# A change to a kernel

A Trainium2 kernel in raw Bass. Each change is traced through the code before it is run; then its result is given, and at the end why.

## The inputs

From the reference program:

~~~python
D_MODEL = 1024
BATCH = 1
SEQ = 512
DEPTH = 2
GRID_W = 64
CTX_LEN = 256
HEAD_DIM = 64
ROPE_THETA = 10000.0
Q_BLOCK = 128
EPS = 1e-6
GLA_HEADS = 4
GLA_DK = 32
GLA_DV = 64
GLA_WIDTH = GLA_HEADS * GLA_DV
GLA_GATE_RANK = 16
GLA_GATE_NORM = 16.0
GLA_CHUNK = 64
MLA_HEADS = 6
MLA_NOPE = 64
MLA_ROPE = 32
MLA_V = 64
MLA_Q_LORA = 256
MLA_KV_LORA = 256
MLA_WIDTH = MLA_HEADS * MLA_V
GQA_HEADS = 6
GQA_KV_HEADS = 2
GQA_GROUP = GQA_HEADS // GQA_KV_HEADS
GQA_WIDTH = GQA_HEADS * HEAD_DIM
D_MIX = GLA_WIDTH + MLA_WIDTH + GQA_WIDTH
GLA_COLS = (GLA_HEADS * GLA_DK, GLA_HEADS * GLA_DK, GLA_WIDTH, GLA_WIDTH, 2 * GLA_GATE_RANK)
MLA_COLS = (MLA_Q_LORA, MLA_KV_LORA, MLA_ROPE, MLA_WIDTH)
GQA_COLS = (GQA_HEADS * HEAD_DIM, GQA_KV_HEADS * HEAD_DIM, GQA_KV_HEADS * HEAD_DIM, GQA_WIDTH)
IN_COLS = GLA_COLS + MLA_COLS + GQA_COLS
D_IN = sum(IN_COLS)
kernel_name = 'hybrid_gla_mla_gqa_diffusion_trunk'
_drawn_inputs = setup_inputs
def setup_inputs(seed: int = 0) -> dict:
    key = jax.random.key(seed)
    ks = jax.random.split(key, 24)
    f32 = jnp.float32
    L = DEPTH
    def nrm(k, shape, s):
        return jax.random.normal(k, shape, f32) * s
    def gain(k, shape):
        return 1.0 + 0.02 * jax.random.normal(k, shape, f32)
    return {
        'x': nrm(ks[0], (BATCH, SEQ, D_MODEL), 1.0),
        'c': nrm(ks[1], (BATCH, D_MODEL), 1.0),
        'ctx': nrm(ks[2], (BATCH, CTX_LEN, D_MODEL), 1.0),
        'c_ctx': nrm(ks[3], (D_MODEL,), 1.0),
        'norm_w': gain(ks[4], (L, D_MODEL)),
        'w_mod': nrm(ks[5], (L, D_MODEL, 3 * D_MODEL), D_MODEL ** -0.5),
        'b_mod': nrm(ks[6], (L, 3 * D_MODEL), 0.01),
        'w_in': nrm(ks[7], (L, D_MODEL, D_IN), D_MODEL ** -0.5),
        'gla_w_a_fwd': nrm(ks[8], (L, GLA_GATE_RANK, GLA_HEADS * GLA_DK), GLA_GATE_RANK ** -0.5),
        'gla_b_a_fwd': nrm(ks[9], (L, GLA_HEADS * GLA_DK), 0.1),
        'gla_w_a_bwd': nrm(ks[10], (L, GLA_GATE_RANK, GLA_HEADS * GLA_DK), GLA_GATE_RANK ** -0.5),
        'gla_b_a_bwd': nrm(ks[11], (L, GLA_HEADS * GLA_DK), 0.1),
        'gla_norm_w': gain(ks[12], (L, GLA_DV)),
        'mla_q_norm_w': gain(ks[13], (L, MLA_Q_LORA)),
        'mla_w_uq': nrm(ks[14], (L, MLA_Q_LORA, MLA_HEADS * (MLA_NOPE + MLA_ROPE)), MLA_Q_LORA ** -0.5),
        'mla_kv_norm_w': gain(ks[15], (L, MLA_KV_LORA)),
        'mla_w_ukv': nrm(ks[16], (L, MLA_KV_LORA, MLA_HEADS * (MLA_NOPE + MLA_V)), MLA_KV_LORA ** -0.5),
        'gqa_q_norm_w': gain(ks[17], (L, HEAD_DIM)),
        'gqa_k_norm_w': gain(ks[18], (L, HEAD_DIM)),
        'w_out': nrm(ks[19], (L, D_MIX, D_MODEL), D_MIX ** -0.5),
        'final_norm_w': gain(ks[20], (D_MODEL,)),
    }
def setup_inputs(seed=0):
    import zlib
    import numpy as np
    out = dict(_drawn_inputs(seed))
    spreads = {}
    factors = {'norm_w': 4.242,
     'b_mod': 3.903,
     'gla_b_a_fwd': 3.726,
     'gla_b_a_bwd': 4.498,
     'gla_norm_w': 8.0,
     'mla_q_norm_w': 8.0,
     'mla_kv_norm_w': 8.0,
     'gqa_q_norm_w': 8.0,
     'gqa_k_norm_w': 8.0,
     'final_norm_w': 2.947}
    for name, (base, spread) in spreads.items():
        noise = np.random.default_rng([zlib.crc32(name.encode()), seed]).standard_normal(out[name].shape)
        drawn = base * np.exp(spread * noise) if base else spread * noise
        out[name] = jnp.asarray(drawn.astype(out[name].dtype))
    for name, factor in factors.items():
        out[name] = (out[name] * factor).astype(out[name].dtype)
    return out
~~~

## The kernel

This version passes the check below. Parts that the changes do not touch are left out, as marked.

~~~python
from contextlib import ExitStack
import numpy as np
import concourse.bass as bass
from concourse import mybir
ALU = mybir.AluOpType
ACT = mybir.ActivationFunctionType
F32 = mybir.dt.float32
F32R = mybir.dt.float32r
BF16 = mybir.dt.bfloat16
I32 = mybir.dt.int32
AX = mybir.AxisListType.X
P = 128
DEPTH = 2
D = 1024
KD = D // P
NC_TOK, NL_TOK = 256, 512
T = NC_TOK + NL_TOK
TILES = T // P
CTX, LAT = (0, NC_TOK), (NC_TOK, NL_TOK)
# ... lines 20 to 22 left out
MLA_H, NOPE, ROPE, LORA = 6, 64, 32, 256
# ... lines 24 to 26 left out
GLA_Q, GLA_K, GLA_V, GLA_Z, GLA_A = 0, 128, 256, 512, 768
MLA_CQ, MLA_CKV, MLA_KR, MLA_Z = 800, 1056, 1312, 1344
GQA_Q, GQA_K, GQA_V, GQA_Z = 1728, 2112, 2240, 2368
V_C, V_CC, V_NORM, V_BMOD, V_MQ, V_MKV, V_GBF, V_GBB, V_GN, V_QN, V_KN, V_ROWS = \
# ... lines 31 to 42 stand in the diff
        ("glaq", 2, GLA_Q), ("glak", 3, GLA_K), ("tok", 0, GLA_V), ("tok", 1, GLA_V + P), ("tok", 2, GQA_V),
        ("z0", 3, GLA_Z), ("z1", 0, GLA_Z + P), ("z2", 1, MLA_Z), ("z3", 2, MLA_Z + P), ("z4", 3, MLA_Z + 2 * P),
        ("z5", 0, GQA_Z), ("z6", 1, GQA_Z + P), ("z7", 2, GQA_Z + 2 * P))]
UNIT_OF = {name: u for u, (name, _, _) in reversed(list(enumerate(UNITS)))}
FIRST = ("small", "cq0", "cq1")
RING = 6
MAX_FROM = (3, 2)
def chunks_of(name, layer):
    query = name[0] == "z" or name in ("cq0", "cq1", "gq0", "gq1", "gq2", "glaq", "q")
    return [LAT] if layer == DEPTH - 1 and query else [CTX, LAT]
# ... lines 53 to 60 left out
def mod_of_head(l, h):
    if 1 <= h <= 4 and l + 1 < DEPTH:
        return "mod", l + 1, h - 1
    if h in (7, 8):
        return "mod", l, h - 3
# ... lines 66 to 78 stand in the diff
        seq += [mod_of_head(l, h) for h in range(12) if mod_of_head(l, h)]
        seq += [("out", l, b) for b in range(2)]
    return seq
W_SEQ = w_blocks()
# ... lines 83 to 85 left out
class Tally:
    def __init__(self, before=None):
        self.before = before
# ... lines 89 to 91 left out
    def sem(self, stage):
        if stage not in self.sems:
            self.sems[stage] = self.ctx.enter_context(self.nc.semaphore(stage))
            self.count[stage] = 0
        return self.sems[stage]
    def up(self, stage, *step, by=1):
        s = self.sem(stage)
        self.count[stage] += by
        self.mark[(stage, step)] = self.count[stage]
        return s, by
    def dma(self, stage, *step):
        return self.up(stage, *step, by=16)
    def at(self, stage, *step):
        return self.sem(stage), self.before.mark[(stage, step)] if self.before else 1
    def let_go(self, group, stage, *step):
        self.freed.setdefault(group, []).append((stage, step))
    def bank(self, group):
        return self.before.order.index(group) % RING if self.before else 0
def build(nc, tally, a, out):
    up, dma, at, let_go = tally.up, tally.dma, tally.at, tally.let_go
    with ExitStack() as ctx:
        tally.ctx, tally.nc = ctx, nc
        def sb(name, shape, dt=F32):
            return ctx.enter_context(nc.sbuf_tensor(name, shape, dt))
        def twice(name, shape):
            with nc.sbuf_tensor(name + "_parts", shape, F32R) as parts:
                pass
            return sb(name, shape), parts
        banks = [ctx.enter_context(nc.psum_tensor(f"bank{i}", [P, 512], F32)) for i in range(RING)]
        pv_banks = [ctx.enter_context(nc.psum_tensor(f"pv{i}", [P, 512], F32)) for i in range(2)]
        def ps(*group):
            return banks[tally.bank(group)]
# ... lines 124 to 130 stand in the diff
              for o in (3072, 2048)]
        qbd = [hA[:, 4096 + 512 * d:4608 + 512 * d].rearrange("p (h t) -> p h t", h=4) for d in range(2)]
        Sbd = [hA[:, 5120 + 512 * d:5632 + 512 * d].rearrange("p (c h v) -> p c h v", c=2, h=4)
               for d in range(2)]
        W, w_lo = twice("W", [P, 2, KD, 512])
        XA = sb("XA", [P, TILES * D])
        X = XA[:].rearrange("p (t n) -> p t n", t=TILES)
# ... lines 138 to 148 left out
        small = sb("small", [P, T])
        cqkv = sb("cqkv", [P, 4, T])
# ... lines 151 to 153 left out
        gqk, gqk_parts = twice("gqk", [P, 4, T])
        glav, glav_parts = twice("glav", [P, TILES, 256])
# ... lines 156 to 161 stand in the diff
                 for e, f in early]
        early_parts = [(gqk[:].rearrange("p f t -> p (f t)").rearrange("p (k n) -> p k n", k=6),
# ... lines 164 to 170 left out
        rt = sb("rt", [P, 2, 512])
        cumA = sb("cumA", [P, 2 * T])
# ... lines 173 to 183 stand in the diff
        sel = con[:, C_SEL:C_SEL + 256].rearrange("p (s n) -> p s n", s=2)
        mask = [con[:, c:c + P].bitcast(I32) for c in (C_MF, C_MB)]
# ... lines 186 to 190 left out
        vec = rt[0:V_ROWS, 0, 0:P]
        vt = sb("vt", [P, V_ROWS])
# ... lines 193 to 195 left out
        modc = sb("modc", [P, 16, 2])
        mA = sb("mA", [P, KD, 2])
        mB = sb("mB", [P, KD, 2])
# ... lines 199 to 203 left out
        ss4 = sb("ss4", [P, 2, 4])
# ... lines 205 to 210 stand in the diff
        y_hi, y_lo = (e[:].rearrange("p (k t) -> p k t", k=KD) for e in (y_hi, y_lo))
# ... lines 212 to 235 left out
            return pv_banks[0] if l == 0 and b < 4 else ps("mod", l, b)
# ... lines 237 to 248 left out
        def _(sp):
            def block_dma(i):
                kind, l, b = W_SEQ[i]
                if i >= 2:
                    sp.wait_ge(*at("filled", "block", i - 2))
                if i in AFTER_IN:
                    sp.wait_ge(*at("filled", "F", AFTER_IN[i], "z7", LAT))
# ... lines 256 to 276 stand in the diff
                if before is None and l:
                    sp.wait_ge(*at("filled", "block", IN_AFTER[l]))
                elif before is not None:
                    sp.wait_ge(*at(*unit_read(l, before)))
                src = a["w_in"][l].rearrange("(k p) n -> p k n", p=P)
# ... lines 282 to 311 stand in the diff
                    unit_dma(l, u)
# ... lines 313 to 315 left out
        def _(pool):
# ... lines 317 to 322 left out
            pool.wait_ge(*at("pool_init", "keep1"))
# ... lines 324 to 335 stand in the diff
                    pool.wait_ge(*at("filled", "ga", l - 1, 1, LAT))
                    pool.wait_ge(*at("filled", "sc", l - 1, heads[-1], 256, TILES - 1))
                pool.dma_start(wa[0:RANK, 0, :], a["gla_w_a_fwd"][l]).then_inc(*dma("wa_in", l))
                pool.dma_start(wa[RANK:2 * RANK, 1, :], a["gla_w_a_bwd"][l]).then_inc(*dma("wa_in", l))
# ... lines 340 to 353 stand in the diff
                    pool.tensor_copy(w[:, :, 3, :, 1 - h, :], w[:, :, 2, :, h, :]).then_inc(*up("swap_q", l))
                pool.wait_ge(*at("filled", "F", l, "z7", LAT))
                pool.memset(hA[:, 2048:4096], 0.0).then_inc(*up("bd_zero", l))
                def head_ones(b):
                    pool.wait_ge(*at("bd_zero", l))
                    pool.memset(kh[b][96:97, :], 1.0).then_inc(*up("kh_ones", l, b))
                    pool.wait_ge(*at("kr_rope", l))
                    pool.wait_ge(*at("kh_ones", l, b))
                    pool.tensor_copy(kh[b][64:96, :], small[64:96, :]).then_inc(*up("kh_rope", l, b))
# ... lines 363 to 374 left out
                pool.wait_ge(*at("round_k", l, 0))
# ... lines 376 to 385 stand in the diff
                    for s in range(2):
                        pool.dma_start(brow[s:s + 1, b, :], a["b_mod"][l:l + 1, 2048 + 512 * b:2560 + 512 * b])\
# ... lines 388 to 394 stand in the diff
                        pool.wait_ge(*at("k_pad", l, 0, 1))
# ... lines 396 to 419 left out
                if l < DEPTH - 1:
                    layer_weights(l + 1)
                    for t in range(2, TILES):
                        pool.wait_ge(*at("resid", l, t, 1))
                        pool.dma_start(x_dram[(t - 2) * P:(t - 1) * P, :], X[:, t, :]).then_inc(*dma("x_saved", l))
            for t in range(2, TILES):
                pool.wait_ge(*at("final", t))
                pool.dma_start(out[0, (t - 2) * P:(t - 1) * P, :], X[:, t, :]).then_inc(*dma("stored"))
# ... lines 428 to 433 stand in the diff
            def mod_rows(l, b):
                if b < 4:
                    act.wait_ge(*at("filled", "mod", l, b))
                    if (l, b) != (0, 0):
                        act.wait_ge(*at("filled", "modT", *((l, b - 1) if b else (l - 1, 3))))
                    act.activation(modrow, mod_bank(l, b)[:], ACT.Copy).then_inc(*up("modrow", l, b))
                    let_go(("mod", l, b), "modrow", l, b)
                else:
                    for s in range(2):
                        act.wait_ge(*at("filled", "gate", l, b - 4, s))
                        act.activation(gate[:, s, 512 * (b - 4):512 * (b - 3)], ps("gate", l, b - 4, s)[:],
                                       ACT.Copy).then_inc(*up("gate_row", l, b - 4, s))
                        let_go(("gate", l, b - 4, s), "gate_row", l, b - 4, s)
# ... lines 447 to 472 left out
            for l in range(DEPTH):
                if l:
# ... lines 475 to 481 stand in the diff
                        act.wait_ge(*at("filled", "block", IN_AFTER[l] + 1))
# ... lines 483 to 489 stand in the diff
                        act.activation(h_f32[:, k, c[0]:sum(c)], src, ACT.Identity, bias=mB[:, k, 1 - part:2 - part],
                                       scale=mA[:, k, 1 - part:2 - part]).then_inc(*up("h_f32", l, k, part))
                        let_go(("xT", l, k, part), "h_f32", l, k, part)
                def turned_copy(t):
                    act.wait_ge(*at("filled", "xr", t, 0))
                    act.activation(hT[:, 0:4, t * P:t * P + P], ps("xr", t, 0)[:].rearrange("p (k t) -> p k t", k=4),
                                   ACT.Copy).then_inc(*up("xr_act", t))
                    let_go(("xr", t, 0), "xr_act", t)
# ... lines 498 to 524 stand in the diff
                        unit_high(u)
                    if item in ("small", "glaq", "glak"):
                        for c in chunks_of(item, l):
                            act.wait_ge(*at("filled", "F", l, item, c))
                            dst = small[:] if item == "small" else glaqk[:, item == "glak", :]
                            act.activation(dst[:, c[0]:sum(c)], ps("F", l, item, c)[:, 0:c[1]], ACT.Copy)\
# ... lines 531 to 537 left out
                            act.activation(tz[:, zi % 2, 0:c[1]], ps("F", l, item, c)[:, 0:c[1]], ACT.Tanh,
                                           scale=0.5).then_inc(*up("ztanh", l, zi))
# ... lines 540 to 543 left out
                            act.activation(glav[:, t, :], ps("tok", l, t)[:, 0:256], ACT.Copy)\
# ... lines 545 to 550 left out
                                act.activation(kd[d][:, c[0]:sum(c)], ps("ga", l, d, c)[:, 0:c[1]], ACT.Abs,
                                               bias=vt[:, col:col + 1]).then_inc(*up("g_abs", l, d, c))
# ... lines 553 to 612 left out
                def head_in(h):
# ... lines 614 to 616 left out
                    for c in chunks_of("q", l):
                        act.wait_ge(*at("filled", "qp", l, h, c))
                        r = 64 if c == LAT else 96
                        act.activation(qh[b][0:r, c[0]:sum(c)], ps("qp", l, h, c)[0:r, 0:c[1]], ACT.Copy)\
# ... lines 621 to 637 stand in the diff
                        act.activation(k_twice[r][0:64, :], gqk[64 * r:64 * r + 64, 3, :], ACT.Copy)\
# ... lines 639 to 686 left out
                def neg_max(h):
# ... lines 688 to 694 stand in the diff
                round_q(0)
                for t in out_tiles(l):
                    o_out(t)
                slot = 0
                recips = [] if l == 0 else [(0, heads[-1], 256)]
                neg_max(0)
                for h in heads:
# ... lines 702 to 710 left out
                    for j, (q0, nq, kt) in enumerate(todo):
# ... lines 712 to 726 left out
                        if m and m[2] < 4 and j == MAX_FROM[l] - 2:
# ... lines 728 to 734 stand in the diff
                            act.wait_ge(*at("y_attn", l, MLA_H - 1, 256))
# ... lines 736 to 752 left out
        def _(dve):
            dve.wait_ge(*at("filled", "vec"))
            dve.tensor_copy(vt[:], ps("vec")[:, 0:V_ROWS]).then_inc(*up("vec_turned"))
# ... lines 756 to 761 left out
            dve.scalar_tensor_tensor(out=sc[:, :, 0:2].rearrange("p k s -> p s k"),
                                     in0=ct[:, 0, :].rearrange("p (s k) -> p s k", s=2), scalar=1.0,
                                     in1=vth[:, 0:16].rearrange("p (s k) -> p s k", s=2),
                                     op0=ALU.add, op1=ALU.mult).then_inc(*up("cond_silu"))
            def mod_cols(l, b):
                dve.wait_ge(*at("filled", "modT", l, b))
# ... lines 768 to 789 stand in the diff
                    dve.wait_ge(*at("filled", "out", l - 1, out_tiles(l - 1)[-1], 1))
# ... lines 791 to 800 stand in the diff
                dve.scalar_tensor_tensor(out=X[:, t, :], in0=X[:, t, :], scalar=rx[:, t:t + 1], in1=fnw,
                                         op0=ALU.mult, op1=ALU.mult).then_inc(*up("final", t))
# ... lines 803 to 807 left out
            for l in range(DEPTH):
                def split_hidden(k):
                    dve.wait_ge(*at("h_f32", l, k, 1))
                    dve.tensor_copy(h_hi[:, k, :], h_f32[:, k, :]).then_inc(*up("h_high", l, k))
                    dve.wait_ge(*at("h_high", l, k))
                    dve.tensor_tensor(h_lo[k], h_f32[:, k, :], h_hi[:, k, :].bitcast(F32), ALU.subtract)\
                        .then_inc(*up("h_split", l, k))
                def unit_low(u):
                    slot = UNITS[u][1]
                    dve.wait_ge(*at("w_high", l, u))
                    dve.tensor_tensor(w_unit_parts[:, 0, slot], w_units[:, 0, slot],
# ... lines 819 to 839 stand in the diff
                        unit_low(u)
                    if item == "small":
                        dve.wait_ge(*at("act_proj", l, "small", LAT))
# ... lines 843 to 856 left out
                            dve.tensor_copy(dst[:, c[0]:sum(c)], ps("F", l, item, c)[:, 0:c[1]])\
# ... lines 858 to 864 left out
                                                     in1=ps("F", l, item, c)[:, 0:c[1]], op0=ALU.add,
# ... lines 866 to 871 left out
                            src = ps("tok", l, t)[:, 256:384].rearrange("p (g v) -> p g v", g=2)
# ... lines 873 to 881 left out
                                dve.tensor_scalar(qd[d][:, c[0]:sum(c)], ps("ga", l, d, c)[:, 0:c[1]],
                                                  vt[:, col:col + 1], 0.0, ALU.add, ALU.min)\
# ... lines 884 to 1009 left out
                    p = ps("qp", l, h, LAT)
# ... lines 1011 to 1025 left out
                def low_parts(h):
                    g, lat = h - MLA_H, lat_of(l)
                    row = 64 * (g % 2)
# ... lines 1029 to 1035 stand in the diff
                                          rounded[64 * r:64 * r + 64, 1, :].bitcast(F32), ALU.subtract)\
# ... lines 1037 to 1087 left out
                    dve.tensor_tensor(modrow, ps("mod", l, b)[:], brow[:, b - 4, :], ALU.add)\
# ... lines 1089 to 1157 left out
        def _(pe):
            def open_(*group):
                tally.order.append(group)
                i = len(tally.order) - 1
                if tally.before and i >= RING:
                    for stage, step in tally.before.freed[tally.before.order[i - RING]]:
                        pe.wait_ge(*at(stage, *step))
                return banks[i % RING]
# ... lines 1166 to 1195 left out
            def mod_turn(l, b):
                if b < 4:
                    if l:
                        q = open_("modT", l, b)
                    else:
                        q = turned_bank(l, b)
                        if b:
                            pe.wait_ge(*at("mod_sum", l, b - 1))
                    pe.wait_ge(*at("modrow", l, b))
                    for f in range(4):
                        mm = pe.transpose(q[:, P * f:P * f + P], modrow[:, P * f:P * f + P], ident)
                    close(mm, "modT", l, b)
                else:
                    for s in range(2):
                        q = open_("gate", l, b - 4, s)
                        pe.wait_ge(*at("modrow_gate", l, b - 4))
                        close(pe.matmul(q[:], sel[:, s, :], modrow, start=True, stop=True), "gate", l, b - 4, s)
# ... lines 1213 to 1220 left out
            def unit_products(p, l, item, c, ks):
                slot = UNITS[UNIT_OF[item]][1]
                pe.wait_ge(*at("w_split", l, UNIT_OF[item]))
                high, low = (w_unit_parts[:, b, slot] for b in (1, 0))
                toks = slice(c[0], sum(c))
                for k in ks:
                    pe.wait_ge(*at("h_split", l, k))
                    pe.matmul(p[:, 0:c[1]], high[:, k, :], h_hi[:, k, toks], start=(k == 0), stop=False)
                    pe.matmul(p[:, 0:c[1]], low[:, k, :], h_hi[:, k, toks], start=False, stop=False)
# ... lines 1230 to 1248 stand in the diff
                        p = open_("xT", l, k, part)
# ... lines 1250 to 1349 left out
                def project_q(h):
# ... lines 1351 to 1355 left out
                    for c in chunks_of("q", l):
                        p = open_("qp", l, h, c)
                        for f in range(2):
                            mm = pe.matmul(p[:, 0:c[1]], wuq[:, f, h, :], cqkv[:, f, c[0]:sum(c)], start=(f == 0),
# ... lines 1360 to 1371 stand in the diff
                    return [(h, q0, t, half, min(nk, 384)) for q0, nq, nk in qbs(l)
# ... lines 1373 to 1388 left out
                def max_rows(h):
                    pe.wait_ge(*at("neg_max", l, h))
                    for q0, nq, nk in qbs(l):
# ... lines 1392 to 1406 stand in the diff
# ... lines 1407 to 1444 left out
                for h in heads:
# ... lines 1446 to 1455 left out
                    units = [(q0, nq, kt, nk // P) for q0, nq, nk in qbs(l) for kt in range(nk // P)]
# ... lines 1457 to 1463 stand in the diff
                                pe.wait_ge(*at("k_low", l, (h - MLA_H) // 3))
                                pe.wait_ge(*at("k_pad", l, 1, 1))
# ... lines 1466 to 1472 stand in the diff
                            pe.matmul(p[:, 0:nq], k_twice[g][:, keys], q_both[h % 2][:, queries], start=True,
# ... lines 1474 to 1561 left out
~~~

## The check

Each version is built for the chip and then run in the instruction-level simulator with its race detector on. The run must end, and the outputs must be finite and agree with the reference within bounds. A version can fail by a data race, a semaphore race, a deadlock, NaN or inf, wrong values, a read of memory that it has not written, or a refusal by the build. The simulator fills memory that was never written with NaN and refuses most reads of bytes that still belong to an earlier tile. The race detector takes semaphore waits and drains, with what follows from them, as order. Queue order serves between TensorE's matmuls and transposes, except in the row-tile case below; on another engine it does not order a compute instruction's write after an earlier compute instruction's read, whatever the distance. It also counts as data races, when nothing orders them, two engines on one PSUM bank and 32-partition quadrant, reads included; two matmuls from different row tiles of one tiling mode into one bank and quadrant; and two Pool instructions in which different Q7 cores both read or both write the same 16 partitions, the cores being counted from each operand's start partition. A wait on an engine's compute instruction covers its earlier compute instructions. Most reads of SBUF or PSUM bytes last written under another tensor's name are refused, padding included.

## Change 1, to the kernel above

~~~diff
--- before.py
+++ after.py
@@ -31,12 +31,12 @@
     0, 8, 16, 32, 80, 84, 88, 90, 92, 94, 96, 98
 C_ID, C_BLK, C_PERM, C_SEL, C_MF, C_MB, C_COSG, C_SING, C_TABM, C_BD, C_END = \
     0, 128, 256, 384, 640, 768, 896, 1408, 1920, 2432, 2436
-SEQ = ["small", "cq0", "cq1", "ga", "ckv0", "ga2", "ss0c", "ckv1", "ss0l", "gq0", "ss1c", "gq1", "ss1l",
+SEQ = ["small", "cq0", "cq1", "ckv0", "ss0c", "ckv1", "ss0l", "ga", "gq0", "ss1c", "ga2", "gq1", "ss1l",
        "gsq0c", "gq2", "gss0c", "gsq0l", "gk", "gss0l", "gsq1c", "glaq", "gss1c", "gsq1l", "glak", "glamul",
        "gss1l", "gsq2c", "tok0", "gss2c", "gsq2l", "tok1", "gss2l", "gsq3c", "tok2", "gss3c", "gsq3l", "tok3",
        "gss3l", "tok4", "kdT", "rope0", "tok5", "rope1", "z0", "rope2", "rope3", "z1", "z2", "z3", "ds0", "z4",
        "z5", "ds1", "z6", "z7"]
-UNITS = [("small", 0, ((0, GLA_A, 32), (32, GLA_A, 32), (64, MLA_KR, 32)))] + \
+UNITS = [("small", 0, ((0, GLA_A, 32), (64, MLA_KR, 32)))] + \
     [(name, slot, ((0, col, P),)) for name, slot, col in (
         ("cq0", 1, MLA_CQ), ("cq1", 2, MLA_CQ + P), ("ckv0", 3, MLA_CKV), ("ckv1", 0, MLA_CKV + P),
         ("gq0", 1, GQA_Q), ("gq1", 2, GQA_Q + P), ("gq2", 3, GQA_Q + 2 * P), ("gk", 1, GQA_K),
@@ -66,13 +66,15 @@
     return None
 def units_split_at(item):
     u = UNIT_OF.get("tok" if item == "tok0" else item)
-    return {None: [], 0: [], UNIT_OF["glak"]: [12, 13], UNIT_OF["tok"]: [14], UNIT_OF["z0"]: [15, 16]}.get(
+    return {None: [], 0: [], 1: [], UNIT_OF["glak"]: [12, 13], UNIT_OF["tok"]: [14], UNIT_OF["z0"]: [15, 16]}.get(
         u, [u + 2] if u is not None and u + 2 < len(UNITS) else [])
 def slot_before(u):
     return max((v for v in range(u) if UNITS[v][1] == UNITS[u][1]), default=None)
 def unit_read(l, u):
     name = UNITS[u][0]
     return ("filled", "tok", l, TILES - 1) if name == "tok" else ("filled", "F", l, name, LAT)
+def mod_column(b):
+    return 512 * b if b >= 4 else D * (b % 2) + 512 * (b // 2)
 def w_blocks():
     seq = []
     for l in range(DEPTH):
@@ -124,7 +126,6 @@
         hA, y_hi = twice("hA", [P, KD * T])
         hT = hA[:].rearrange("p (k t) -> p k t", k=KD)
         qh = [hA[:, 2 * i * T:(2 * i + 1) * T] for i in range(2)]
-        kh = [hA[:, (2 * i + 1) * T:(2 * i + 2) * T] for i in range(2)]
         prob = [hA[:, 3072 + 512 * i:3584 + 512 * i] for i in range(4)]
         rd, un = hA[:, 5120:5632], hA[:, 5632:6144]
         Ab = [[hA[:, o + 512 * d:o + 512 * d + 512].rearrange("p (h t) -> p h t", h=4) for d in range(2)]
@@ -156,6 +157,7 @@
         vg = sb("vg", [P, TILES, 2, 192])
         wuq, wuq_parts = twice("wuq", [P, 2, MLA_H, 128])
         wukv, wukv_parts = twice("wukv", [P, 2, MLA_H, 128])
+        w_kv = wukv[:].rearrange("p f h c -> p (f h c)").rearrange("p (f s h c) -> p f s h c", f=2, s=2, h=MLA_H)
         early = [[(gqk[:].rearrange("p f t -> p (f t)"), glaqk[:].rearrange("p f t -> p (f t)")),
                   (cqkv[:].rearrange("p f t -> p (f t)"), glav[:].rearrange("p t c -> p (t c)"))][i] for i in range(2)]
         early = [[(e[:, 512 * k:512 * k + 512] if k < 6 else f[:, 512 * (k - 6):512 * (k - 5)]) for k in range(KD)]
@@ -173,11 +175,11 @@
         cum = [cumA[:, d * T:(d + 1) * T] for d in range(2)]
         brow = cumA[:, 0:1024].rearrange("p (b n) -> p b n", b=2)
         modrow = cumA[:, 1024:1536]
-        w_units = W[:].rearrange("p a k n -> p (a k n)").rearrange("p (b s k n) -> p b s k n", b=2, s=4, k=KD)
-        w_unit_parts = w_lo[:].rearrange("p a k n -> p (a k n)").rearrange("p (b s k n) -> p b s k n", b=2, s=4, k=KD)
+        w_units = W[:].rearrange("p a k n -> p (a k n)").rearrange("p (b k s n) -> p b s k n", b=2, s=4, k=KD)
+        w_unit_parts = w_lo[:].rearrange("p a k n -> p (a k n)").rearrange("p (b k s n) -> p b s k n", b=2, s=4, k=KD)
         h_f32 = XA[:].rearrange("p (k t) -> p k t", k=KD)
         rounded = sb("rounded", [P, 2, T], F32R)
-        h_low = sb("h_low", [P, 5, T], F32R)
+        h_low_f32, h_low = twice("h_low", [P, 5, T])
         qr, kr = rounded[0:96, 0, :], rounded[0:96, 1, :]
         con = sb("con", [P, C_END])
         ident, blk, perm = con[:, C_ID:C_ID + P], con[:, C_BLK:C_BLK + P], con[:, C_PERM:C_PERM + P]
@@ -205,6 +207,7 @@
         mxp = sb("mxp", [P, TILES, 2])
         nmx = sb("nmx", [P, 2, TILES])
         x_dram = nc.dram_tensor("x_between_layers", [NL_TOK, D], F32, kind="Internal").ap()
+        kh = [hA[:, T:2 * T], h_low_f32[:, 0, :], hA[:, 3 * T:4 * T]]
         q_both, q_high = ([y_hi[:, (2 * i + o) * T:(2 * i + o + 1) * T] for i in range(2)] for o in range(2))
         k_twice, k_low = ([e[:].rearrange("p f h c -> p (f h c)")[:, o * T:(o + 1) * T]
                            for e in (wuq_parts, wukv_parts)] for o in range(2))
@@ -256,21 +259,15 @@
                 dst = W[:, i % 2]
                 stage = f"w_half{i % 2}"
                 src = a["w_mod" if kind == "mod" else "w_out"][l].rearrange("(k p) n -> p k n", p=P)
-                if kind == "mod" and b < 4:
-                    for half in range(2):
-                        sp.dma_start(dst[:, :, 256 * half:256 * half + 256],
-                                     src[:, :, D * half + 256 * b:D * half + 256 * b + 256]).then_inc(*dma(stage, i))
-                else:
-                    sp.dma_start(dst, src[:, :, 512 * b:512 * b + 512]).then_inc(*dma(stage, i))
+                c = mod_column(b) if kind == "mod" else 512 * b
+                sp.dma_start(dst, src[:, :, c:c + 512]).then_inc(*dma(stage, i))
             def early_mod_dma(b):
                 src = a["w_mod"][0].rearrange("(k p) n -> p k n", p=P)
                 if b >= 2:
                     sp.wait_ge(*at("filled", "mod", 0, b - 2))
-                for half in range(2):
-                    c = slice(D * half + 256 * b, D * half + 256 * b + 256)
-                    for part, ks in zip(early_parts[b % 2], (slice(0, 6), slice(6, KD))):
-                        sp.dma_start(part[:, :, 256 * half:256 * half + 256], src[:, ks, c])\
-                            .then_inc(*dma(f"w_early{b % 2}", b))
+                c = mod_column(b)
+                for part, ks in zip(early_parts[b % 2], (slice(0, 6), slice(6, KD))):
+                    sp.dma_start(part, src[:, ks, c:c + 512]).then_inc(*dma(f"w_early{b % 2}", b))
             def unit_dma(l, u):
                 name, slot, cols = UNITS[u]
                 before = slot_before(u)
@@ -282,30 +279,15 @@
                 for o, c, n in cols:
                     sp.dma_start(w_units[:, 0, slot, :, o:o + n], src[:, :, c:c + n])\
                         .then_inc(*dma(f"w_unit{slot}", l, u))
-            def rows(r, n, src):
-                sp.dma_start(vec[r:r + n, :], src).then_inc(*dma("vec_in"))
-            rows(V_C, 8, a["c"][0, :].rearrange("(k p) -> k p", p=P))
-            rows(V_CC, 8, a["c_ctx"].rearrange("(k p) -> k p", p=P))
-            rows(V_NORM, 16, a["norm_w"].rearrange("l (k p) -> (l k) p", p=P))
-            rows(V_BMOD, 48, a["b_mod"].rearrange("l (k p) -> (l k) p", p=P))
-            rows(V_MQ, 4, a["mla_q_norm_w"].rearrange("l (k p) -> (l k) p", p=P))
-            rows(V_MKV, 4, a["mla_kv_norm_w"].rearrange("l (k p) -> (l k) p", p=P))
-            rows(V_GBF, 2, a["gla_b_a_fwd"])
-            rows(V_GBB, 2, a["gla_b_a_bwd"])
-            for r, name in ((V_GN, "gla_norm_w"), (V_QN, "gqa_q_norm_w"), (V_KN, "gqa_k_norm_w")):
-                for half in range(2):
-                    sp.dma_start(vec[r:r + 2, half * 64:half * 64 + 64], a[name]).then_inc(*dma("vec_in"))
-            sp.dma_start(con[:, C_ID:C_ID + P], a["consts"][:, C_ID:C_ID + P]).then_inc(*dma("ident_in"))
             for t in range(TILES):
                 src = a["ctx"][0, t * P:(t + 1) * P, :] if t < 2 else a["x"][0, (t - 2) * P:(t - 1) * P, :]
                 sp.dma_start(X[:, t, :], src).then_inc(*dma(f"x_in{t}"))
-            unit_dma(0, 0)
             early_mod_dma(0)
-            unit_dma(0, 1)
-            unit_dma(0, 2)
-            for b in range(1, 4):
-                early_mod_dma(b)
-            unit_dma(0, 3)
+            early_mod_dma(1)
+            src = a["w_in"][0].rearrange("(k p) n -> p k n", p=P)
+            sp.dma_start(W[:, 0, :, P:4 * P], src[:, :, MLA_CQ:MLA_CQ + 3 * P]).then_inc(*dma("w_first", 0))
+            early_mod_dma(2)
+            early_mod_dma(3)
             sp.dma_start(con[:, P:C_END], a["consts"][:, P:C_END]).then_inc(*dma("con_in"))
             for l in range(DEPTH):
                 for u in range(0 if l else 4, len(UNITS)):
@@ -324,12 +306,12 @@
             pool.memset(keep[:, 0:T:CHUNK], 0.0).then_inc(*up("pool_init", "end"))
             def round_k(l, h):
                 pool.wait_ge(*at("k_in", l, h, LAT))
-                pool.wait_ge(*at("kh_rope", l, h % 2))
+                pool.wait_ge(*at("kh_rope", l, h % 3))
                 if h >= 1:
                     pool.wait_ge(*at("filled", "mx", l, h - 1, 256, TILES - 1, 1))
                 elif l:
                     pool.wait_ge(*at("filled", "out", l - 1, TILES - 1, 1))
-                pool.tensor_copy(kr, kh[h % 2][0:96, :]).then_inc(*up("round_k", l, h))
+                pool.tensor_copy(kr, kh[h % 3][0:96, :]).then_inc(*up("round_k", l, h))
             def layer_weights(l):
                 pool.wait_ge(*at("pool_init", "wa"))
                 if l:
@@ -340,14 +322,16 @@
                 for f in range(2):
                     pool.dma_start(wuq[:, f, :, 0:96], a["mla_w_uq"][l, f * P:(f + 1) * P, :].rearrange(
                         "p (h c) -> p h c", h=MLA_H)).then_inc(*dma("wu_in", l))
-                    pool.dma_start(wukv[:, f, :, :], a["mla_w_ukv"][l, f * P:(f + 1) * P, :].rearrange(
-                        "p (h c) -> p h c", h=MLA_H)).then_inc(*dma("wu_in", l))
+                    for half in range(2):
+                        pool.dma_start(w_kv[:, f, half], a["mla_w_ukv"][l, f * P:(f + 1) * P, :].rearrange(
+                            "p (h s c) -> p s h c", h=MLA_H, s=2)[:, half]).then_inc(*dma("wu_in", l))
             layer_weights(0)
             for l in range(DEPTH):
-                pool.wait_ge(*at("w_unit0", l, 0))
+                pool.wait_ge(*(at("w_unit0", l, 0) if l else at("w_small", 0)))
                 for h in range(2):
                     w = w_units[:, 0, 0].rearrange("p k (g b s j) -> p k g b s j", g=4, b=2, s=2)
                     pool.tensor_copy(w[:, :, 3, :, 1 - h, :], w[:, :, 2, :, h, :]).then_inc(*up("swap_kr", l))
+                pool.memset(w_units[:, 0, 0, :, 32:64], 0.0).then_inc(*up("swap_kr", l))
                 pool.wait_ge(*at("wu_in", l))
                 for h in range(2):
                     w = wuq[:].rearrange("p f h (g b s j) -> p (f h) g b s j", g=4, b=2, s=2)
@@ -376,10 +360,11 @@
                 pool.memset(vm[:, :, :, 64:128], 1.0).then_inc(*up("vm_ones", l))
                 pool.wait_ge(*at("vm_ones", l))
                 head_ones(1)
+                head_ones(2)
                 pool.wait_ge(*at("kd_exp", l, 1))
                 if l:
                     pool.wait_ge(*at("modrow_gate", l - 1, 1))
-                pool.wait_ge(*at("kh_rope", l, 1))
+                pool.wait_ge(*at("kh_rope", l, 2))
                 pool.memset(brow, 0.0).then_inc(*up("brow_zero", l))
                 pool.wait_ge(*at("brow_zero", l))
                 for b in range(2):
@@ -388,7 +373,7 @@
                             .then_inc(*dma("brow_in", l))
                 for h in heads[1:MLA_H]:
                     round_k(l, h)
-                pool.wait_ge(*at("filled", "kp", l, MLA_H - 1, LAT))
+                pool.wait_ge(*at("filled", "qp", l, MLA_H - 1, LAT))
                 pool.wait_ge(*at("round_k", l, MLA_H - 1))
                 for g in range(2):
                     if g:
@@ -428,6 +413,23 @@
             pool.wait_ge(*at("stored"))
         @block.scalar
         def _(act):
+            def rows(r, n, src):
+                act.dma_start(vec[r:r + n, :], src).then_inc(*dma("vec_in"))
+            rows(V_C, 8, a["c"][0, :].rearrange("(k p) -> k p", p=P))
+            rows(V_CC, 8, a["c_ctx"].rearrange("(k p) -> k p", p=P))
+            rows(V_NORM, 16, a["norm_w"].rearrange("l (k p) -> (l k) p", p=P))
+            rows(V_BMOD, 48, a["b_mod"].rearrange("l (k p) -> (l k) p", p=P))
+            rows(V_MQ, 4, a["mla_q_norm_w"].rearrange("l (k p) -> (l k) p", p=P))
+            rows(V_MKV, 4, a["mla_kv_norm_w"].rearrange("l (k p) -> (l k) p", p=P))
+            rows(V_GBF, 2, a["gla_b_a_fwd"])
+            rows(V_GBB, 2, a["gla_b_a_bwd"])
+            for r, name in ((V_GN, "gla_norm_w"), (V_QN, "gqa_q_norm_w"), (V_KN, "gqa_k_norm_w")):
+                for half in range(2):
+                    act.dma_start(vec[r:r + 2, half * 64:half * 64 + 64], a[name]).then_inc(*dma("vec_in"))
+            act.dma_start(con[:, C_ID:C_ID + P], a["consts"][:, C_ID:C_ID + P]).then_inc(*dma("ident_in"))
+            src = a["w_in"][0].rearrange("(k p) n -> p k n", p=P)
+            for o, c, n in UNITS[0][2]:
+                act.dma_start(w_units[:, 0, 0, :, o:o + n], src[:, :, c:c + n]).then_inc(*dma("w_small", 0))
             act.wait_ge(*at("vec_turned"))
             act.activation(ct[:, 0, :], vt[:, 0:16], ACT.Tanh, scale=0.5).then_inc(*up("cond_tanh"))
             act.preload_act_table_set("natural_log_exp_and_others")
@@ -475,7 +477,7 @@
                     x_rstd(l, list(range(TILES)))
                 def unit_high(u):
                     slot = UNITS[u][1]
-                    act.wait_ge(*at(f"w_unit{slot}", l, u))
+                    act.wait_ge(*(at("w_first" if u else "w_small", 0) if l == 0 and u < 4 else at(f"w_unit{slot}", l, u)))
                     if u == 0:
                         act.wait_ge(*at("swap_kr", l))
                     if slot_before(u) is None and l:
@@ -483,7 +485,7 @@
                     act.activation(w_unit_parts[:, 1, slot], w_units[:, 0, slot], ACT.Copy).then_inc(*up("w_high", l, u))
                 def modulate(k):
                     for part, c in ((0, CTX), (1, LAT)):
-                        act.wait_ge(*at("mod_cols", l, k // 2 if l == 0 else 3))
+                        act.wait_ge(*at("mod_cols", l, 1 + 2 * (k // 4) if l == 0 else 3))
                         if l:
                             act.wait_ge(*at("filled", "xT", l, k, part))
                         src = ps("xT", l, k, part)[:, 0:c[1]] if l else hT[:, k, c[0]:sum(c)]
@@ -498,27 +500,30 @@
                 if l == 0:
                     for t in range(TILES):
                         x_rstd(0, [t])
-                        if t:
+                        if t % 2 == 0 and t:
                             turned_copy(t - 1)
                     turned_copy(TILES - 1)
+                    act.wait_ge(*at("xr_act", TILES - 1))
+                    act.wait_ge(*at("xr_dve", TILES - 1, 1))
                     unit_high(0)
-                    mod_rows(0, 0)
+                    for half in range(2):
+                        for b in range(2):
+                            mod_rows(0, 2 * half + b)
+                            if not half and b:
+                                unit_high(1)
+                                unit_high(2)
+                        for k in range(4):
+                            modulate(4 * half + k)
+                    unit_high(3)
+                else:
+                    unit_high(0)
                     unit_high(1)
-                    unit_high(2)
-                    act.wait_ge(*at("xr_act", TILES - 1))
-                    act.wait_ge(*at("xr_dve", TILES - 1))
-                    for b in range(4):
-                        if b:
-                            mod_rows(0, b)
-                        modulate(2 * b)
-                        modulate(2 * b + 1)
-                else:
                     act.wait_ge(*at("xhat", l, TILES - 1))
                     act.wait_ge(*at("x_saved", l - 1))
                     for k in range(KD):
                         modulate(k)
-                    for u in range(3):
-                        unit_high(u)
+                    unit_high(2)
+                    unit_high(3)
                 zi = 0
                 for item in SEQ:
                     for u in units_split_at(item):
@@ -621,17 +626,19 @@
                             .then_inc(*up("q_in", l, h, c))
                         if c == CTX:
                             let_go(("qp", l, h, c), "q_in", l, h, c)
-                    for c in (CTX, LAT):
+                    for c in (CTX, LAT) if h % 2 == 0 else ():
                         act.wait_ge(*at("filled", "kp", l, h, c))
-                        act.activation(kh[b][0:64, c[0]:sum(c)], ps("kp", l, h, c)[0:64, 0:c[1]], ACT.Copy)\
-                            .then_inc(*up("k_in", l, h, c))
-                        let_go(("kp", l, h, c), "k_in", l, h, c)
+                        for e in range(2):
+                            act.activation(kh[(h + e) % 3][0:64, c[0]:sum(c)],
+                                           ps("kp", l, h, c)[64 * e:64 * e + 64, 0:c[1]], ACT.Copy)\
+                                .then_inc(*up("k_in", l, h + e, c))
+                        let_go(("kp", l, h, c), "k_in", l, h + 1, c)
                 def gqa_in(h, part):
                     g, lat, b = h - MLA_H, lat_of(l), h % 2
                     src = gqk[64 * (g % 2):64 * (g % 2) + 64, g // 2, lat]
                     if part == 1 and g == 0:
                         act.wait_ge(*at("filled", "mx", l, MLA_H - 1, 256, TILES - 1, 1))
-                        act.wait_ge(*at("filled", "kp", l, MLA_H - 1, LAT))
+                        act.wait_ge(*at("filled", "qp", l, MLA_H - 1, LAT))
                         act.activation(rounded[:, 1, :], gqk[:, 3, :], ACT.Copy).then_inc(*up("k_high", l))
                     if part == 1 and g < 2:
                         r = g
@@ -688,7 +695,7 @@
                     for q0, nq, nk in qbs(l):
                         act.wait_ge(*at("filled", "nm", l, h, q0))
                         queries = (qh if h < MLA_H else q_high)[h % 2]
-                        act.activation(queries[96:97, q0:q0 + nq], ps("nm", l, h, q0)[96:97, 0:nq], ACT.Copy)\
+                        act.activation(queries[96:97, q0:q0 + nq], ps("nm", l, h, q0)[0:1, 0:nq], ACT.Copy)\
                             .then_inc(*up("nm_row", l, h, q0))
                         let_go(("nm", l, h, q0), "nm_row", l, h, q0)
                 head_in(0)
@@ -728,7 +735,7 @@
                             mod_rows(*m[1:])
                         if m and m[2] >= 4 and j == MAX_FROM[l] + 1:
                             act.wait_ge(*at("filled", "vp", l, TILES - 1))
-                            act.wait_ge(*at("filled", "kp", l, MLA_H - 1, LAT))
+                            act.wait_ge(*at("filled", "qp", l, MLA_H - 1, LAT))
                             mod_rows(*m[1:])
                         if h == heads[-1] and j == TILES - 1:
                             act.wait_ge(*at("filled", "sc", l, h - 1, 256, TILES - 1))
@@ -768,22 +775,25 @@
                 if b == 0 and l:
                     dve.wait_ge(*at("mod_cols", l - 1, 3))
                     dve.wait_ge(*at("h_f32", l - 1, KD - 1, 1))
+                kind, half = b % 2, b // 2
                 src = turned_bank(l, b)[:].rearrange("p (f j r) -> p f r j", f=4, j=4)[:, :, 0:2, :]
-                dve.tensor_reduce(modc[:, 4 * b:4 * b + 4, :], src, AX, ALU.add).then_inc(*up("mod_sum", l, b))
+                at_ = 8 * kind + 4 * half
+                dve.tensor_reduce(modc[:, at_:at_ + 4, :], src, AX, ALU.add).then_inc(*up("mod_sum", l, b))
                 let_go(("modT", l, b), "mod_sum", l, b)
-                bm, ks = V_BMOD + 24 * l + 2 * b, slice(2 * b, 2 * b + 2)
+                ks = slice(4 * half, 4 * half + 4)
+                bm, nw = V_BMOD + 24 * l + at_, V_NORM + 8 * l + 4 * half
+                bias = vt[:, bm:bm + 4].unsqueeze(2).broadcast_to([P, 4, 2])
                 dve.wait_ge(*at("mod_sum", l, b))
-                dve.tensor_tensor(mB[:, ks, :], modc[:, 4 * b:4 * b + 2, :],
-                                  vt[:, bm:bm + 2].unsqueeze(2).broadcast_to([P, 2, 2]), ALU.add)\
-                    .then_inc(*up("mod_b", l, b))
-                dve.tensor_tensor(mA[:, ks, :], modc[:, 4 * b + 2:4 * b + 4, :],
-                                  vt[:, bm + 8:bm + 10].unsqueeze(2).broadcast_to([P, 2, 2]), ALU.add)\
-                    .then_inc(*up("mod_a", l, b))
-                dve.wait_ge(*at("mod_a", l, b))
-                nw = V_NORM + 8 * l + 2 * b
-                dve.scalar_tensor_tensor(out=mA[:, ks, :], in0=mA[:, ks, :], scalar=1.0,
-                                         in1=vt[:, nw:nw + 2].unsqueeze(2).broadcast_to([P, 2, 2]),
-                                         op0=ALU.add, op1=ALU.mult).then_inc(*up("mod_cols", l, b))
+                if kind == 0:
+                    dve.tensor_tensor(mB[:, ks, :], modc[:, at_:at_ + 4, :], bias, ALU.add)\
+                        .then_inc(*up("mod_cols", l, b))
+                else:
+                    dve.tensor_tensor(mA[:, ks, :], modc[:, at_:at_ + 4, :], bias, ALU.add)\
+                        .then_inc(*up("mod_a", l, b))
+                    dve.wait_ge(*at("mod_a", l, b))
+                    dve.scalar_tensor_tensor(out=mA[:, ks, :], in0=mA[:, ks, :], scalar=1.0,
+                                             in1=vt[:, nw:nw + 4].unsqueeze(2).broadcast_to([P, 4, 2]),
+                                             op0=ALU.add, op1=ALU.mult).then_inc(*up("mod_cols", l, b))
             def xhat(l, t):
                 dve.wait_ge(*at("x_rstd", l, t))
                 if l and t == 0:
@@ -791,10 +801,12 @@
                 dve.tensor_scalar(xn[:, t, :], X[:, t, :], rx[:, t:t + 1], None, ALU.mult)\
                     .then_inc(*up("xhat", l, t))
             def turned_copy(t):
-                dve.wait_ge(*at("filled", "xr", t, 1))
-                dve.tensor_copy(hT[:, 4:KD, t * P:t * P + P], ps("xr", t, 1)[:].rearrange("p (k t) -> p k t", k=4))\
-                    .then_inc(*up("xr_dve", t))
-                let_go(("xr", t, 1), "xr_dve", t)
+                for half in ((1,) if t % 2 else (0, 1)):
+                    dve.wait_ge(*at("filled", "xr", t, half))
+                    dve.tensor_copy(hT[:, 4 * half:4 * half + 4, t * P:t * P + P],
+                                    ps("xr", t, half)[:].rearrange("p (k t) -> p k t", k=4))\
+                        .then_inc(*up("xr_dve", t, half))
+                    let_go(("xr", t, half), "xr_dve", t, half)
             def final(t):
                 dve.wait_ge(*at("x_rstd", DEPTH, t))
                 dve.wait_ge(*at("fnw_in"))
@@ -819,21 +831,24 @@
                                       w_unit_parts[:, 1, slot].bitcast(F32), ALU.subtract).then_inc(*up("w_split", l, u))
                 if l == 0:
                     unit_low(0)
-                    mod_cols(0, 0)
-                    unit_low(1)
-                    unit_low(2)
-                    for b in range(4):
-                        if b:
-                            mod_cols(0, b)
-                        split_hidden(2 * b)
-                        split_hidden(2 * b + 1)
+                    for half in range(2):
+                        for b in range(2):
+                            mod_cols(0, 2 * half + b)
+                        if not half:
+                            unit_low(1)
+                            unit_low(2)
+                        for k in range(4):
+                            split_hidden(4 * half + k)
+                    unit_low(3)
                 else:
                     for t in range(TILES):
                         xhat(l, t)
+                    unit_low(0)
+                    unit_low(1)
                     for k in range(KD):
                         split_hidden(k)
-                    for u in range(3):
-                        unit_low(u)
+                    unit_low(2)
+                    unit_low(3)
                 zi = 0
                 for item in SEQ:
                     for u in units_split_at(item):
@@ -1029,7 +1044,7 @@
                     if g < 2:
                         r = g
                         dve.wait_ge(*at("k_high", l))
-                        dve.wait_ge(*at("filled", "kp", l, MLA_H - 1, LAT))
+                        dve.wait_ge(*at("filled", "qp", l, MLA_H - 1, LAT))
                         dve.tensor_copy(k_twice[r][64:P, :], gqk[64 * r:64 * r + 64, 3, :])\
                             .then_inc(*up("k_twice", l, r))
                         dve.tensor_tensor(k_low[r][0:64, :], gqk[64 * r:64 * r + 64, 3, :],
@@ -1230,19 +1245,19 @@
                     mm = pe.matmul(p[:, 0:c[1]], high[:, k, :], h_lo[k][:, toks], start=False, stop=(k == KD - 1))
                 return mm
             pe.wait_ge(*at("cond_silu"))
-            mod(0, 0)
-            mod_turn(0, 0)
-            ahead = []
-            for b in range(4):
-                if b < 3:
-                    mod(0, b + 1)
-                    mod_turn(0, b + 1)
-                if b == 0:
-                    ahead = [(item, c, open_("F", 0, item, c)) for item in FIRST for c in chunks_of(item, 0)]
+            for b in range(2):
+                mod(0, b)
+                mod_turn(0, b)
+            ahead = [(item, c, open_("F", 0, item, c)) for item in FIRST for c in chunks_of(item, 0)]
+            for k in range(KD):
                 for item, c, p in ahead:
-                    mm = unit_products(p, 0, item, c, (2 * b, 2 * b + 1))
-                    if b == 3:
+                    mm = unit_products(p, 0, item, c, (k,))
+                    if k == KD - 1:
                         close(mm, "F", 0, item, c)
+                if k in (0, 2):
+                    mod(0, 2 + k // 2)
+                if k in (1, 3):
+                    mod_turn(0, 2 + k // 2)
             for l in range(DEPTH):
                 for k in range(KD) if l else ():
                     for part, tiles in ((0, (0, 1)), (1, (2, 3, 4, 5))):
@@ -1360,12 +1375,12 @@
                                            stop=(f == 1))
                         close(mm, "qp", l, h, c)
                 def project_k(h):
-                    if h >= MLA_H:
+                    if h >= MLA_H or h % 2:
                         return
                     for c in (CTX, LAT):
                         p = open_("kp", l, h, c)
                         for f in range(2):
-                            mm = pe.matmul(p[0:64, 0:c[1]], wukv[:, f, h, 0:64], cqkv[:, 2 + f, c[0]:sum(c)],
+                            mm = pe.matmul(p[:, 0:c[1]], w_kv[:, f, 0, h:h + 2].rearrange("p h c -> p (h c)"), cqkv[:, 2 + f, c[0]:sum(c)],
                                            start=(f == 0), stop=(f == 1))
                         close(mm, "kp", l, h, c)
                 def max_groups(h):
@@ -1392,15 +1407,14 @@
                         p = open_("nm", l, h, q0)
                         for j in range(nq // P):
                             t = q0 // P + j
-                            mm = pe.matmul(p[96:97, P * j:P * j + P], nmx[:, h % 2, t:t + 1], ident, start=True,
-                                           stop=True)
+                            mm = pe.transpose(p[0:1, P * j:P * j + P], nmx[:, h % 2, t:t + 1], ident)
                         close(mm, "nm", l, h, q0)
                 def values(tiles):
                     for t in tiles:
                         p = open_("vp", l, t)
                         for f in range(2):
                             mm = pe.matmul(p[:, 0:384].rearrange("p (h v) -> p h v", h=MLA_H),
-                                           cqkv[:, 2 + f, t * P:t * P + P], wukv[:, f, :, 64:128],
+                                           cqkv[:, 2 + f, t * P:t * P + P], w_kv[:, f, 1],
                                            start=(f == 0), stop=(f == 1))
                         close(mm, "vp", l, t)
                 slot = [0]
@@ -1457,7 +1471,7 @@
                     for j, (q0, nq, kt, nkt) in enumerate(units):
                         if kt == 0:
                             pe.wait_ge(*at("nm_row", l, h, q0))
-                            pe.wait_ge(*at("kh_ones", l, 1))
+                            pe.wait_ge(*at("kh_ones", l, 2))
                             if h >= MLA_H:
                                 pe.wait_ge(*at("q_both", l, h))
                                 pe.wait_ge(*at("q_low", l, h))
@@ -1466,7 +1480,7 @@
                         p = open_("sc", l, h, q0, kt)
                         keys, queries = slice(kt * P, kt * P + P), slice(q0, q0 + nq)
                         if h < MLA_H:
-                            mm = pe.matmul(p[:, 0:nq], kh[h % 2][0:97, keys], qh[h % 2][0:97, queries],
+                            mm = pe.matmul(p[:, 0:nq], kh[h % 3][0:97, keys], qh[h % 2][0:97, queries],
                                            start=True, stop=True)
                         else:
                             g = (h - MLA_H) // 3
~~~

### Trace

**Step 1, hunks in order.**
- `SEQ`: `ga` and `ga2` move later. `small` loses its second `GLA_A` copy (columns 32:64).
- `units_split_at`: unit 1 maps to `[]`. `mod_column` is new.
- `kh` leaves `hA` pairs and becomes three buffers, the middle one `h_low_f32[:, 0, :]`. `h_low` becomes a `twice` pair.
- `w_kv` regroups `wukv` as (f, s, h, c).
- `w_units` and `w_unit_parts` become k-major, with slots inside each 512 columns.
- SP: whole 512-column mod blocks, and one `w_first` DMA for units 1 to 3. The vec, identity and unit 0 DMAs move to ACT, with `w_small`.
- Pool: `h % 3`, split `wukv` DMAs, a memset of columns 32:64, `head_ones(2)`, and a `qp` wait for `kp`.
- ACT, DVE and PE: mod by halves, new unit order, shared `xr` copies, paired `kp`, `nm` by transpose into row 0.

**Step 2, unit 0 columns.** Are columns 32:64 and 96:128 written before `unit_high(0)` reads all 128? The DMAs write 0:32 and 64:96. Pool waits for `w_small` (mark 32, two DMAs), copies group 2 to group 3, then memsets 32:64. All three increment `swap_kr` under key `l`, so `at("swap_kr", l)` is the third count, and ACT waits for it. In layer 1 Pool waits for `w_unit0` key (1, 0), whose DMA waited for block `IN_AFTER[l]`, so the memset is ordered after the PE reads. The `wa` rows are 0:32, so zeros in small rows 32:64 carry no gate term in the printed code; the `ga` matmul itself is left out.

**Step 3, slot layout and `w_first`.** Slot s, row k is now `W[:, 0, k, 128s:128s+128]`. `W[:, 0, :, P:4*P]` is slots 1, 2, 3. The source starts at 800: 800, 928 and 1056 are exactly cq0, cq1 and ckv0. `unit_low` overwrites the same positions that it reads. Half 0 and half 1 keep their old extent, so the block waits cover the same bytes.

**Step 4, split schedule.** Units 0, 1, 2, 3 are split before the loop in both layers. In the loop, cq0 gives `[]`, cq1 gives `[4]`, ckv0 gives `[5]`; glaq (9) gives `[11]`, glak `[12, 13]`, and z5 (19) gives `[21]`, the last unit. Each is split once. Unit 4 reuses slot 0 and its DMA waits for small's LAT product. ACT and DVE keep the same order 0, 1, 2, 3.

**Step 5, mod columns.** b = 0, 1, 2, 3 gives columns 0, 1024, 512, 1536. `at_` is 0, 8, 4, 12. For b = 3 the bias rows are `V_BMOD + 24l + 12`, the scale rows 12 to 15, and `nw` is norm rows 4 to 7. These match. In layer 0 `modulate(k)` waits for `mod_cols` 1 when k < 4 and 3 otherwise; the DVE wait also covers the earlier `mB` write. The layer 1 overwrite of `mB` waits for `h_f32` (0, 7, 1).

**Step 6, is the start-up a cycle?** PE: mod 0, turn 0, mod 1, turn 1, products k=0, mod 2, k=1, turn 2, k=2, mod 3, k=3, turn 3, k=4 to 7. ACT does rows 0 and 1, units 1 and 2, modulate 0 to 3, then row 2, whose product needs, of the `h_split` marks, only 0. Products k=4 need `mod_cols` 3, and turn 3 precedes them. mod 1 is issued after turn 0, which waited for modrow 0; likewise mod 3 comes after turn 2, so `pv_banks[0]` is not overwritten early. Early DMA 2 waits for mod 0. The six ahead groups fill RING exactly, and none is needed by mod in layer 0. No cycle appears.

**Step 7, `xr` copies.** ACT copies half 0 of t = 1, 3, 5; DVE copies half 1 always and half 0 of t = 0, 2, 4. All 12 groups have one `let_go`. For example `xr(4,0)` reuses the bank of `xr(1,0)`, freed by ACT after `x_rstd` 2, which waits for nothing later. ACT waits for `xr_act` 5 and `xr_dve` (5, 1) before modulate, so `hT` is complete and `X` may be overwritten. DVE's call sites are left out.

**Step 8, three key buffers.** Pairs go (0,1) to kh 0,1; (2,3) to kh 2,0; (4,5) to kh 1,2. At head 2 the write into kh[0] replaces head 0; at head 4 it replaces heads 1 and 2 while head 3 uses kh[0]. The order needed is that scores of h-2 are finished, which qh[h%2] reuse needs as well; `head_in`'s opening lines are left out. In GQA, `q_high[1]` lies on kh[2], last used by head 5, as it lay on old kh[1]; `q_high[0]` lies on kh[0], last used by head 3.

**Step 9, kh[1] in `h_low`.** Are hidden low parts still read? Head 0's `kp` is filled after z7 in PE order, and Pool waits for z7 LAT. The PE read of rows 0:97 finds rows 0:64 from ACT, 64:96 and 96 from Pool, all under the name `h_low`. In layer 1 DVE rewrites it after `h_f32`, which waits for `xT`, issued on PE after the layer 0 scores. Another unseen alias of `h_low` cannot be ruled out.

**Step 10, Pool neighbours.** `head_ones(2)` memsets row 96 by core 0 after a copy on partitions 64:96 by cores 0 and 1: no shared partition. The later `brow` memset waits for `kh_rope` 2. `round_k` waits for `kh_rope` h % 3, and PE's `kh_ones` wait now names 2, covering 1.

**Step 11, `kp` and values.** `w_kv` holds 2·2·6·64 = 1536 elements, as `wukv` does. DMA shapes are [128, 6, 64] on both sides. `h:h+2` joins to 128 contiguous columns. ACT reads rows 64:128 and writes 0:64, and the bank is freed on `k_in` h+1, the last reader. The final `kp` is head 4's, so `qp` of head 5 is later on PE; `vp` has its own wait before the gate rows.

**Step 12, `nm`.** `nmx` [128, 1] transposed against `ident` gives [1, 128] in fp32, and ACT moves row 0 to row 96. The Trainium skill's "PSUM — Partial Sum Buffer" says that each `first_mm` clears only bits, so four pieces in one bank keep their data.

**Step 13, `ga` moved.** PE, ACT and DVE walk the same `SEQ`, so ring order agrees. The scratch bytes of `ga`, now spanning `ss1c`, are in left-out lines.

**Step 14, weighing.** Nothing printed fails. The riskiest new access is ACT's write of kh[(h+1)%3], closed by the `filled kp` wait for `h_low` and by the rotation in step 8. Residual doubt lies in unseen aliases and the `ga` move. The forecast is a pass.

Verdict before the run: it passes the check (chance of passing: 80 in 100).

### Result

The version passed the check. It also gave the right result on a Trainium2 chip.

## Why change 1 passed

A near version deadlocked:

~~~text
DeadlockException: Deadlock detected!
simulate(): machine quiescent with 32 timeline(s) still parked — deadlock:
  core 0 I-197: parked on SemWait { wait: SyncWait { sync_type: semaphore, id: 111, ant_name: Some("w_unit0"), wait_mode: sem_ge_imm, wait_value: Some(192), wait_reg: None }, receive_overhead_ns: 35 }
  core 0 I-2470: parked on SemWait { wait: SyncWait { sync_type: semaphore, id: 155, ant_name: Some("w_high"), wait_mode: sem_ge_imm, wait_value: Some(1), wait_reg: None }, receive_overhead_ns: 7 }
[cut]
~~~

From that version to this one:

~~~diff
--- before.py
+++ after.py
@@ -328,5 +328,5 @@
             layer_weights(0)
             for l in range(DEPTH):
-                pool.wait_ge(*at("w_unit0", l, 0))
+                pool.wait_ge(*(at("w_unit0", l, 0) if l else at("w_small", 0)))
                 for h in range(2):
                     w = w_units[:, 0, 0].rearrange("p k (g b s j) -> p k g b s j", g=4, b=2, s=2)
@@ -430,5 +430,5 @@
             src = a["w_in"][0].rearrange("(k p) n -> p k n", p=P)
             for o, c, n in UNITS[0][2]:
-                act.dma_start(w_units[:, 0, 0, :, o:o + n], src[:, :, c:c + n]).then_inc(*dma("w_unit0", 0, 0))
+                act.dma_start(w_units[:, 0, 0, :, o:o + n], src[:, :, c:c + n]).then_inc(*dma("w_small", 0))
             act.wait_ge(*at("vec_turned"))
             act.activation(ct[:, 0, :], vt[:, 0:16], ACT.Tanh, scale=0.5).then_inc(*up("cond_tanh"))
@@ -478,5 +478,5 @@
                 def unit_high(u):
                     slot = UNITS[u][1]
-                    act.wait_ge(*(at("w_first", 0) if l == 0 and 0 < u < 4 else at(f"w_unit{slot}", l, u)))
+                    act.wait_ge(*(at("w_first" if u else "w_small", 0) if l == 0 and u < 4 else at(f"w_unit{slot}", l, u)))
                     if u == 0:
                         act.wait_ge(*at("swap_kr", l))
~~~

The easiest place to break is the move of unit 0's layer 0 DMAs from the SP queue to ACT. `Tally.up` numbers increments in the order in which the code is traced, and SP's block precedes ACT's. A semaphore shared by both engines therefore gets marks in trace order, not run order. The separate stage `w_small` keeps it right: only ACT's two DMAs increment it, so its mark is 32.

The near version used `dma("w_unit0", 0, 0)` on ACT. SP had already counted units 4, 11, 15 and 19 of layer 0 (64), then layer 1's unit 0 in two DMAs (32) and the same four units (64), 160 in all. ACT's two raise the mark to 192, the value in the message, so the wait for unit 0 asked for every increment that `w_unit0` ever gets. SP's later increments need products that follow unit 0's split, so it could not be reached. `w_high` parked at 1 is unit 0's high part, which sits behind that wait; likely the waiter is DVE's `unit_low(0)`. The message does not name the engine of I-197; Pool's wait and ACT's `unit_high(0)` both asked for that mark. The rule comes from the code's `Tally`, and the message's 192 confirms it.

The trace in hindsight. Step 2 came nearest to the deciding point: it recounted `w_small` as "mark 32, two DMAs", which is right. It did not ask why a new name was needed, or how marks are numbered when two engines raise one semaphore, so the main risk was passed over rather than closed. Steps 2 (the `ga` product), 7 (DVE's call sites), 8 (the start of `head_in`), 9 (other aliases of `h_low`) and 13 (scratch of `ga`) rested on left-out lines. The pass settles those doubts for the simulator, and the correct result on the chip shows no harm there in that run.

To carry over. When a DMA moves to another engine's queue in a kernel that numbers semaphore marks by trace order, recompute the mark of each wait on its semaphore: increments traced earlier but run later inflate it, and the wait may then depend on itself.
